# A change to a kernel

A Trainium2 kernel in raw Bass. Each change is traced through the code before it is run; then its result is given, and at the end why.

## The inputs

From the reference program:

~~~python
D_MODEL = 1024
BATCH = 1
SEQ = 256
DEPTH = 1
CHUNK = 64
D_POOL = D_MODEL // 2
POOL_WINDOWS = (2, 4, 8, 16)
POOL_GROUPS = len(POOL_WINDOWS)
POOL_GROUP_DIM = D_POOL // POOL_GROUPS
D_CONV = D_MODEL // 2
CONV_WIDTH = 3
D_IN = D_POOL + 3 * D_CONV + 2 * D_MODEL
N_KEYS = 128
N_EXPERTS = N_KEYS * N_KEYS
PEER_HEADS = 8
PEER_QUERY_DIM = 256
PEER_HALF = PEER_QUERY_DIM // 2
PEER_TOPK = 16
PEER_TOKEN_BLOCK = 128
RMS_EPS = 1e-6
HEAD_DIM = 64
MIX_WIDTH = D_MODEL
RWKV_WIDTH = MIX_WIDTH // 2
MOBA_WIDTH = MIX_WIDTH - RWKV_WIDTH
RWKV_HEADS = RWKV_WIDTH // HEAD_DIM
MOBA_HEADS = MOBA_WIDTH // HEAD_DIM
DECAY_LORA = max(32, int(round(1.8 * D_MODEL ** 0.5 / 32)) * 32)
AAA_LORA = max(32, int(round(1.8 * D_MODEL ** 0.5 / 32)) * 32)
GATE_LORA = max(32, int(round(0.6 * D_MODEL ** 0.8 / 32)) * 32)
RWKV_LN_EPS = 64e-5
RWKV_PROJ = 3 * RWKV_WIDTH + DECAY_LORA + AAA_LORA + GATE_LORA
MOBA_PROJ = 3 * MOBA_WIDTH
IN_COLS = RWKV_PROJ + MOBA_PROJ
TOP_K = 4
def setup_inputs(seed=0):
    out = dict(first_inputs(seed))
    for name, value in second_inputs(seed + 1).items():
        if name != "x":
            out[name + "_2"] = value
    return out
def setup_inputs(seed=0):
    import zlib
    import numpy as np
    out = dict(_drawn_inputs(seed))
    spreads = {}
    factors = {'pool_scale': 2.718,
     'norm1_g_2': 3.817,
     'rwkv_w_up_2': 8.0,
     'rwkv_k_k_2': 36.216,
     'rwkv_k_a_2': 3.604,
     'rwkv_ln_g_2': 38.848,
     'rwkv_ln_b_2': 64.0,
     'q_norm_g_2': 6.982,
     'k_norm_g_2': 7.706,
     'b_router_2': 45.304,
     'b_gate_up_2': 64.0,
     'b_down_2': 190.288,
     'norm2_g_2': 8.0}
    for name, (base, spread) in spreads.items():
        noise = np.random.default_rng([zlib.crc32(name.encode()), seed]).standard_normal(out[name].shape)
        drawn = base * np.exp(spread * noise) if base else spread * noise
        out[name] = __import__('jax').numpy.asarray(drawn.astype(out[name].dtype))
    for name, factor in factors.items():
        out[name] = (out[name] * factor).astype(out[name].dtype)
    return out
~~~

## The kernel

This version passes the check below. Parts that the changes do not touch are left out, as marked.

~~~python
from contextlib import ExitStack
import numpy as np
import concourse.bass as bass
from concourse import mybir
F32 = mybir.dt.float32
U32 = mybir.dt.uint32
I32 = mybir.dt.int32
ALU = mybir.AluOpType
ACT = mybir.ActivationFunctionType
AX_X = mybir.AxisListType.X
P = 128
D = 1024
T = 256
TT = T // P
KD = D // P
CW = 256
# ... lines 17 to 31 left out
NH = 8
HD = 64
CL = 32
NC = T // CL
LN_EPS = 64e-5
NE = 32
TOPE = 4
CAP = 64
# ... lines 40 to 45 left out
MBANK = ((4, 5), (6, 7))
V_BANK = (4, 5)
GRAM_BANK = (4, 0)
FG_BANK = (4, 5, 2, 3)
Y_BANK = (0, 1, 4, 5)
# ... lines 51 to 76 left out
    for tt in range(TT):
# ... lines 78 to 125 left out
    at = {"sum": 0, "norm": 1, "gain": 2, "norm1": 3, "xn": 4, "xres": 5, "turn": 6, "msq": 20, "msum": 21, "rms": 22, "qk": 23, "mscore0": 24, "soft": 26,
          "exp": 27, "prob0": 28, "prob1": 28, "mturn0": 30, "mturn1": 31, "att": 33,
          "mixl": 23, "loin": 24, "lora": 26, "sigw": 27, "scan": 29, "mixk": 29, "ksum": 31, "kn": 31, "exps": 32, "mixr": 32,
          "kmod": 33, "rkk": 34, "bonus": 35, "gup": 36, "mixv": 36, "kk": 37, "tilde": 38, "bon": 39, "tok": 40,
          "gram0": 42, "gram1": 43, "nt": 44, "aff": 40, "z1": 64, "wu": 65, "phi0": 71, "phi1": 72, "q2": 78, "yp": 79,
          "ys": 82, "ln1": 88, "ln2": 90, "ln3": 91, "tn0": 99, "tn1": 100, "norm2": 100, "route": 104, "wr": 8, "more": 8}
# ... lines 132 to 190 left out
def build(nc, xd, stream, colsd, matsd, rowsd, badad, expert_uv, w_gate_up, w_down, bias_moe, out):
    with ExitStack() as ctx:
        def sb(name, shape, dt=F32):
            return ctx.enter_context(nc.sbuf_tensor(name, shape, dt))
        def sem(name):
            return ctx.enter_context(nc.semaphore(name))
        ring = sb("ring", [P, SLOTS, CHUNK])
        xres = sb("xres", [P, TT, D])
        gates_mats = sb("gates_mats", [P, 2 * D + N_MATS])
        gates = gates_mats[:, 0:2 * D].rearrange("p (a d) -> p a d", a=2)
        mats = gates_mats[:, 2 * D:2 * D + N_MATS]
        cols = sb("cols", [P, N_COLS])
        modcols = sb("modcols", [P, 4, KD])
        evcols = sb("evcols", [P, 2, KD])
        ident = sb("ident", [P, P])
        ones = sb("ones", [P, P])
        headblk = sb("headblk", [P, P])
        mask_st = sb("mask_st", [P, 2, CL])
        mask_ts = sb("mask_ts", [P, CL])
        ident_c = sb("ident_c", [P, CL])
        ident2 = sb("ident2", [P, HD])
        late = sb("late", [P, 2 * P])
        before = late[:, 0:P]
        iota_slot = late[:, P:2 * P]
        peer_w = sb("peer_w", [P, 1, 4])
        iota16 = sb("iota16", [P, TOPK])
        iota_e = sb("iota_e", [P, NE + 1])
        bias_of = sb("bias_of", [P, CAP])
        brow_r = sb("brow_r", [P, NE])
        stat = sb("stat", [P, 16])
        picks = sb("picks", [P, TT, NE])
        AR = 24256
        arena = sb("arena", [P, AR])
        psum = ctx.enter_context(nc.psum_tensor("psum", [P, 8, 512], F32))
# ... lines 225 to 256 left out
        S = area(4096, TT, HP, NK)
# ... lines 258 to 269 left out
        peer_i = area(19904, TT, HK).bitcast(U32)
        peer_h = late[:].rearrange("p (a k) -> p a k", a=TT)
        ada_sum = area(0, 2, 4, CW)
        brow = gates_mats[:, 512:2048].rearrange("p (i c) -> p i c", i=N_PARTS)
# ... lines 274 to 279 stand in the diff
        full_ts = peer_g[:, 0, :]
        def tiles(at0, at1, *dims):
            return [area(at0, *dims), area(at1, *dims)]
        xn3 = tiles(0, 17536, D)
# ... lines 284 to 291 left out
        sc = [area(7168, NH, P), area(17536, NH, T)]
# ... lines 293 to 303 left out
        gg = tiles(14208, 13312, 4, P)
        bon = tiles(14720, 13824, 4, P)
        bt = tiles(15232, 14336, 4, P)
        kt_ = tiles(15744, 14848, 4, P)
        ar = tiles(16256, 15360, 4, 2, P)
        restart = tiles(0, 11024, P)
        tok = tiles(3584, 3072, 4, W2)
        wu = tiles(5632, 5120, NH, P)
        gr = tiles(6656, 6144, 2, NH, 2 * CL)
        nts = tiles(7680, 7168, NH, CL)
        si = tiles(7936, 7424, NH, 2, CL)
        pw_t = tiles(8448, 7936, NH, CL)
        az = tiles(8704, 8192, NH, 2, HD)
        phi = tiles(11776, 11264, P // CL, 4, HD)
        qt = tiles(9728, 9216, 4, P)
        yT = tiles(15232, 14336, 4, P)
        dn = tiles(5632, 7168, 4, P)
        dsq = tiles(6144, 7680, 4, P)
        drs = tiles(6656, 8192, 4, P)
        ga_t = tiles(7680, 6656, 512)
        state_a = [mats[:, 256 * i:256 * i + 256].rearrange("p (a b) -> p a b", a=4) for i in range(2)]
        states = [area(256 * i, 4, HD) for i in range(3)] + [state_a[0], state_a[1], state_a[0], area(16896, 4, HD),
                                                            area(20096, 4, HD)]
# ... lines 327 to 353 left out
        shifted_col = peer_g[:, 0, 4 * NC:4 * NC + 15].unsqueeze(2)
# ... lines 355 to 362 left out
        vec_step = sem("vec_step")
# ... lines 364 to 425 left out
        tok_mm = sem("tok_mm")
        tok_ready = sem("tok_ready")
# ... lines 428 to 443 left out
        st_out = sem("st_out")
        ys_mm = sem("ys_mm")
        ys_out = sem("ys_out")
        ln_mm = sem("ln_mm")
        ln_sq = sem("ln_sq")
        ln_norm = sem("ln_norm")
        y_done = sem("y_done")
# ... lines 451 to 509 left out
            return ((NE - 1) * E_PAIRS + q) % PLACES
        def further_passes(eng, work):
            eng.wait_ge(count_ready, 1)
            count = eng.value_load(most_i[0:1, 0:1], min_val=0, max_val=T)
            with eng.If(count > CAP):
# ... lines 515 to 520 stand in the diff
            for tt in range(TT):
                sp.dma_start(xres[:, tt, :], xd[tt * P:(tt + 1) * P, :]).then_inc(loaded_x[tt], 16)
            sp.dma_start(cols[:], colsd).then_inc(loaded_c, 16)
            held = {}
# ... lines 525 to 576 left out
        def _(pool):
# ... lines 578 to 597 left out
            make(pool.memset(stat[:, 6:7], EPS))
            make(pool.memset(stat[:, 7:8], LN_EPS))
# ... lines 600 to 633 left out
        def _(act):
            norms = [0]
            def deviation(tt, to=2):
                norms[0] += 1
                act.wait_ge(ms_ready, norms[0])
                act.activation(stat[:, to + tt:to + tt + 1], stat[:, tt:tt + 1], ACT.Sqrt).then_inc(std_ready, 1)
            def tile_turned(n, dst, tt, banks, scale=None, bias=None):
                for j in range(2):
                    act.wait_ge(turned[n], 2 * tt + j + 1)
                    ts = slice(tt * P, (tt + 1) * P)
                    src = psum[:, banks[j], :].rearrange("p (a t) -> p a t", a=4)
                    if scale is None:
                        act.copy(dst[:, 4 * j:4 * j + 4, ts], src).then_inc(hT_ready[n], 4)
                    else:
                        for i in range(4):
                            k = 4 * j + i
                            act.activation(dst[:, k, ts], src[:, i, :], ACT.Identity, scale=scale(k),
                                           bias=bias(k)).then_inc(hT_ready[n], 1)
# ... lines 652 to 655 left out
            for k in range(KD):
                act.wait_ge(turned[0], k // 2 + 1)
                act.activation(hT[:, k, :], psum[:, 4 + k // 2, k % 2 * T:k % 2 * T + T], ACT.Copy,
                               scale=col("g_mix", k)).then_inc(hT_ready[0], 1)
# ... lines 660 to 663 left out
            act.dma_start(brow_r[:], rowsd[:, 2 * D:2 * D + NE].to_broadcast([P, NE])).then_inc(loaded_p, 16)
            act.wait_ge(consts, 1)
            def modulation(i):
                act.wait_ge(mod_mm, i + 1)
                part = ADA_PARTS[i]
                if part in (2, 5):
                    for h in range(2):
                        if part == 2:
                            act.copy(gates[:, 0, 512 * h:512 * h + 512], psum[:, 2 + h, :]).then_inc(mod_out, 1)
                        else:
                            rows = slice(CAP * h, CAP * h + CAP)
# ... lines 675 to 679 left out
            for n in range(N_Z):
# ... lines 681 to 688 left out
                if n == 6:
                    act.wait_ge(p_ready, 1)
                    act.dma_start(gffn, rowsd[:, 0:D].to_broadcast([P, D])).then_inc(loaded_rows, 16)
                if 0 < ADA_AT.get(n, 0) < 5:
                    modulation(ADA_AT[n] - 1)
                if ADA_AT.get(n) == 4:
                    act.wait_ge(group_mm, 1)
                    for g in range(POOL_G):
                        act.activation(aT[:, g, :], psum[:, GROUP_BANK[g], (g % 2) * T:(g % 2) * T + T], ACT.Copy,
                                       scale=col("pool_scale", g)).then_inc(a_ready, 1)
# ... lines 699 to 718 left out
            def gate_exp(g):
                act.wait_ge(exp_in, g + 1)
                tt, h, n = GROUPS[g]
                at = slice(h * TOPK, (h + n) * TOPK)
                act.activation(peer_g[:, tt, at], peer_g[:, tt, at], ACT.Exp).then_inc(exp_out, 1)
            def weight(c):
# ... lines 725 to 731 left out
                act.activation(peer_w[:, 0, c % 4:c % 4 + 1], one, ACT.Copy,
                               scale=peer_g[:, tt, k:k + 1]).then_inc(weight_step, 1)
# ... lines 734 to 736 left out
                act.activation(diag[:, c % 4, :], ident2[:], ACT.Copy,
                               scale=peer_w[:, 0, c % 4:c % 4 + 1]).then_inc(diag_ready, 1)
            def attention(tt):
                a, b = tt * P, (tt + 1) * P
                nk = tt + 1
                B0, B1 = MBANK[tt]
                for q, dst in enumerate((mq[tt], mk[:, :, a:b], mv[:, tt, :].rearrange("p (a t) -> p a t", a=4))):
                    yield "mb%d.1" % (2 * q + 1)
                    act.wait_ge(chunk_done, AT["mb", MB_ORDER[2 * q + 1], tt] + 1)
# ... lines 746 to 751 stand in the diff
                act.activation(mrs[tt], mrs[tt], ACT.Exp, scale=-0.5).then_inc(m_norm, 1)
                yield "exp"
                act.wait_ge(mexp_in, tt + 1)
                for h in range(NH):
                    act.activation(sc[tt][:, h, :], sc[tt][:, h, :], ACT.Exp, scale=float(HD) ** -0.5,
                                   bias=mx[:, 0, h:h + 1], accum_out=mx[:, 1, h:h + 1]).then_inc(mexp_out, 1)
# ... lines 758 to 766 left out
            def mixer(tt):
# ... lines 768 to 773 left out
                for j in range(1 if tt else 2):
                    act.wait_ge(turned[2], 2 * tt + j + 1)
                    src = psum[:, j, :].rearrange("p (a t) -> p a t", a=4)
                    for i in range(4):
                        k = 4 * j + i
                        act.activation(hT3[tt][:, k, :], src[:, i, :], ACT.Identity, scale=evcols[:, 0, k:k + 1],
                                       bias=modcols[:, 0, k:k + 1]).then_inc(hT_ready[2], 1)
# ... lines 781 to 785 left out
                        act.copy(pt[tt][:, 2 * i:2 * i + 4, 1:], src).then_inc(rw_out, 1)
                    else:
                        act.copy(pt[tt][0:LAST, 14, 1:], src[0:LAST, 2, :])
                        act.copy(pt[tt][:, 12:14, 1:], src[:, 0:2, :]).then_inc(rw_out, 1)
# ... lines 790 to 795 stand in the diff
                act.activation(ps[tt][0:LAST, 14, :], ps[tt][0:LAST, 14, :], ACT.Sigmoid).then_inc(lora_in, 1)
                yield "rw3.1"
                columns(1)
                yield "sigw"
                for i, dst, bias in ((0, wd[tt], "w0"), (1, aa[tt], "a0")):
                    act.wait_ge(lora_mm, 3 * tt + i + 1)
                    for c in range(4):
                        act.activation(dst[:, c, :], psum[:, i, c * P:(c + 1) * P], ACT.Sigmoid,
                                       bias=col(bias, c)).then_inc(sig_out, 1)
# ... lines 805 to 810 stand in the diff
                act.activation(t1[tt], t1[tt], ACT.Exp, scale=-0.5).then_inc(knorm_out, 1)
                c = float(np.exp(-0.5))
                act.wait_ge(log_ready, tt + 1)
                act.activation(bt[tt], pc[tt], ACT.Exp, scale=c).then_inc(dec_out, 1)
                act.wait_ge(dec_out, 3 * tt + 1)
                act.activation(pc[tt], pc[tt], ACT.Exp, scale=-c).then_inc(dec_out, 1)
                act.activation(wd[tt], wd[tt], ACT.Exp, scale=-c).then_inc(dec_out, 1)
# ... lines 818 to 821 left out
                act.copy(gg[tt], psum[:, 2, :].rearrange("p (a t) -> p a t", a=4)).then_inc(sig_out, 1)
                yield "tok"
                for i in range(0, 4, 2):
                    act.wait_ge(tok_mm, 4 * tt + i + 1)
                    dst = tok[tt][:, i, :].rearrange("p (h c) -> p h c", h=NH) if i else az[tt][:, :, 0, :]
                    act.copy(dst, psum[:, i, :].rearrange("p (h c) -> p h c", h=NH)).then_inc(tok_ready, 1)
                for lv in range(1, 5):
                    yield "pow%d" % lv
# ... lines 830 to 841 stand in the diff
                    if m:
                        yield "norm2"
                        deviation(tt)
                    yield "tn%d" % m
# ... lines 846 to 854 left out
            act.dma_start(gfin, rowsd[:, D:2 * D].to_broadcast([P, D])).then_inc(loaded_rows, 16)
# ... lines 856 to 875 left out
            act.wait_ge(ys_mm, 2 * TT)
            act.copy(gmoe, gmoe_first).then_inc(gmoe_moved, 1)
            act.wait_ge(exp_in, len(GROUPS) + 1)
            act.activation(eqe, eqe, ACT.Exp).then_inc(exp_out, 1)
# ... lines 880 to 882 left out
            def experts(p):
                front(p * (NE + 1))
                with act.Fori(0, NE) as e:
# ... lines 886 to 888 left out
                    act.activation(sg, ag, ACT.Sigmoid, scale=ALPHA).then_inc(sg_ready, 1)
# ... lines 890 to 897 left out
        def _(dve):
            steps = [0]
            def ordered(ins):
                steps[0] += 1
                ins.then_inc(vec_step, 1)
                dve.wait_ge(vec_step, steps[0])
            norms = [0]
            def norm(tt, dst, src):
                norms[0] += 1
                dve.tensor_tensor_reduce(dst, src, src, 1.0 / D, EPS, ALU.mult, ALU.add,
                                         stat[:, tt:tt + 1]).then_inc(ms_ready, 1)
                dve.wait_ge(std_ready, norms[0])
                ordered(dve.reciprocal(stat[:, 4 + tt:5 + tt], stat[:, 2 + tt:3 + tt]))
                dve.wait_ge(ms_ready, norms[0])
            def scaled(tt, dst, src):
                return dve.tensor_scalar(dst, src, stat[:, 4 + tt:5 + tt], None, ALU.mult)
# ... lines 914 to 918 left out
            for tt in range(TT):
                dve.wait_ge(loaded_x[tt], 16)
                dve.tensor_tensor_reduce(xn[:, tt, :], xres[:, tt, :], xres[:, tt, :], 1.0 / D, EPS, ALU.mult, ALU.add,
                                         stat[:, tt:tt + 1]).then_inc(ms_ready, 1)
# ... lines 923 to 932 left out
            for g in range(POOL_G):
                dve.tensor_scalar(few[:, g, :], few[:, g, :], float(2 << g), None, ALU.min).then_inc(vec_step, 1)
            steps[0] += POOL_G
            dve.wait_ge(vec_step, steps[0])
            ordered(dve.reciprocal(few, few))
            dve.tensor_scalar(bias_of[NE:2 * NE], bias_of[NE:2 * NE], -float(NE), None, ALU.add).then_inc(vec_step, 1)
# ... lines 939 to 941 left out
            def ada_part(i):
# ... lines 943 to 948 left out
                for k in range(KD):
                    for a, b in runs:
# ... lines 951 to 957 left out
                        if k < KD - 1:
                            ins.then_inc(vec_step, 1)
# ... lines 960 to 962 left out
                    if k < KD - 1:
                        dve.wait_ge(vec_step, steps[0])
# ... lines 965 to 976 left out
            dve.tensor_tensor(pT[:, 0:4:2, :], q_a[:, 0:4:2, 16:], cnt[:, 0:4:2, :], ALU.mult).then_inc(vec_step, 1)
# ... lines 978 to 986 left out
            for t in range(4):
                dve.tensor_scalar(cT[:, t, :], cv[:, t, 0:T], col("conv_w", t), None, ALU.mult).then_inc(vec_step, 1)
            steps[0] += 4
            dve.wait_ge(vec_step, steps[0])
            for w in (1, 2):
                for t in range(4):
                    dve.scalar_tensor_tensor(cT[:, t, :], cv[:, t, w:w + T], col("conv_w", 4 * w + t), cT[:, t, :],
                                             ALU.mult, ALU.add).then_inc(vec_step, 1)
                steps[0] += 4
                dve.wait_ge(vec_step, steps[0])
# ... lines 997 to 1008 left out
            def gated(tt, ks):
                ts = slice(tt * P, (tt + 1) * P)
                for k in ks:
# ... lines 1012 to 1015 left out
                    dve.tensor_tensor(ga, ab[:, 0, :], ga, ALU.mult).then_inc(vec_step, 1)
                    steps[0] += 1
                    ordered(dve.tensor_tensor(gb, ab[:, 1, :], gb, ALU.mult))
                    dve.tensor_tensor(mT[:, k, ts], ga, gb, ALU.add).then_inc(m_ready, 1)
# ... lines 1020 to 1039 left out
            dve.tensor_tensor(ident2[:], ident[:, 0:HD], ident[:, HD:P], ALU.add).then_inc(gate_made, 1)
# ... lines 1041 to 1043 left out
            def step(n, op):
                for i in range(n):
                    op(i).then_inc(vec_step, 1)
                steps[0] += n
                dve.wait_ge(vec_step, steps[0])
# ... lines 1049 to 1138 left out
            def bank4(bank):
                return psum[:, bank, :].rearrange("p (a t) -> p a t", a=4)
            def attention(tt):
# ... lines 1142 to 1168 left out
                dve.tensor_scalar(mx[:, 0, :], mx[:, 0, :], -float(HD) ** -0.5, None, ALU.mult).then_inc(mexp_in, 1)
                for par in range(2):
                    yield "prob%d" % par
                    hs = slice(4 * par, 4 * par + 4)
                    dve.wait_ge(mexp_out, NH * tt + 4 * par + 4)
# ... lines 1174 to 1177 left out
            def mixer(tt):
# ... lines 1179 to 1190 left out
                dve.tensor_tensor(x[:, 0:512], x[:, 0:512], psum[:, 6 * tt, :], ALU.add).then_inc(vec_step, 1)
                for i in range(2):
                    rows, o = slice(64 * i, 64 * i + 64), 64 * (1 - i)
                    dve.tensor_tensor(x[rows, 512:], x[rows, 512:], psum[o:o + 64, 6 * tt + 1, :],
                                      ALU.add).then_inc(vec_step, 1)
                steps[0] += 3
                dve.wait_ge(vec_step, steps[0])
# ... lines 1198 to 1211 left out
                dve.scalar_tensor_tensor(one(0), one(8), one(10), stat[:, 6:7], ALU.mult, ALU.add).then_inc(ms_ready, 1)
# ... lines 1213 to 1243 left out
                differences(12, 14).then_inc(vec_step, 1)
# ... lines 1245 to 1255 left out
                for c in range(4):
                    dve.tensor_scalar(kk[tt][:, c, :], k[:, c, :], col("k_k", c), None, ALU.mult).then_inc(vec_step, 1)
                steps[0] += 4
                dve.wait_ge(vec_step, steps[0])
# ... lines 1260 to 1262 left out
                for c in range(4):
                    dve.tensor_tensor_scan(pc[tt][:, c, :], restart[tt], wd[tt][:, c, :], 0.0, ALU.mult,
                                           ALU.add).then_inc(vec_step, 1)
                steps[0] += 4
                dve.wait_ge(vec_step, steps[0])
# ... lines 1268 to 1270 left out
                dve.tensor_scalar(t1[tt], bank4(0), 1e-24, None, ALU.max).then_inc(kn_in, 1)
# ... lines 1272 to 1279 left out
                for c in range(4):
                    dve.tensor_scalar(t2[tt][:, c, :], aa[tt][:, c, :], -1.0, col("k_a", c), ALU.add,
                                      ALU.mult).then_inc(vec_step, 1)
                steps[0] += 4
                dve.wait_ge(vec_step, steps[0])
# ... lines 1285 to 1295 left out
                if tt == 0:
                    dve.tensor_copy(shifted_col[:, 0:14], p_[:, 0:14, P:PT1]).then_inc(vec_step, 1)
                    steps[0] += 1
# ... lines 1299 to 1306 left out
                dve.tensor_tensor(bt[tt], bt[tt], aa[tt], ALU.mult).then_inc(vec_step, 1)
                steps[0] += 1
                dve.wait_ge(dec_out, 3 * tt + 3)
                dve.tensor_copy(pl[:, :, 4 * tt:4 * tt + 4], pc[tt][:, :, CL - 1:P:CL]).then_inc(vec_step, 1)
                steps[0] += 1
                dve.scalar_tensor_tensor(ar[tt][:, :, 0, :], kk[tt], -1.0, wd[tt], ALU.mult, ALU.mult).then_inc(vec_step, 1)
                steps[0] += 1
                ordered(dve.tensor_tensor(ar[tt][:, :, 1, :], r, pc[tt], ALU.mult))
                yield "bon"
                dve.wait_ge(bon_mm, tt + 1)
                dve.tensor_tensor(bon[tt], bank4(1), v, ALU.mult).then_inc(tilde, 1)
# ... lines 1318 to 1322 left out
                for c in range(4):
                    dve.scalar_tensor_tensor(bon[tt][:, c, :], bon[tt][:, c, :], col("ln_b", c), gg[tt][:, c, :], ALU.add,
                                             ALU.mult).then_inc(vec_step, 1)
                steps[0] += 4
                dve.wait_ge(vec_step, steps[0])
                for c in range(4):
                    dve.tensor_scalar(gg[tt][:, c, :], gg[tt][:, c, :], col("ln_g", c), None,
# ... lines 1330 to 1338 stand in the diff
                    src = psum[:, GRAM_BANK[i]:GRAM_BANK[i] + 2, 0:2 * P].rearrange("p b (c x) -> p b c x", c=4)
                    mask = mask_st[:].rearrange("p a t -> p (a t)").unsqueeze(1).unsqueeze(1)
                    dve.tensor_tensor(gr[tt][:, i, :, :].rearrange("p (c b) x -> p b c x", b=2), src,
                                      mask.to_broadcast([P, 2, 4, 2 * CL]), ALU.mult).then_inc(gram_out, 1)
                yield "nt"
                dve.wait_ge(gram_out, 2 * tt + 1)
                sh = [P, NH, CL]
                dve.tensor_tensor(si[tt][:, :, 1, :], gr[tt][:, 0, :, 0:CL], ident_c[:].unsqueeze(1).to_broadcast(sh),
                                  ALU.add).then_inc(nt_out, 1)
                dve.wait_ge(nt_mm, tt + 1)
                dve.tensor_tensor(nts[tt].rearrange("p (c b) t -> p b c t", b=2),
                                  psum[:, 2:4, 0:P].rearrange("p b (c t) -> p b c t", c=4),
                                  mask_ts[:].unsqueeze(1).unsqueeze(1).to_broadcast([P, 2, 4, CL]),
                                  ALU.mult).then_inc(nt_out, 1)
                for lv in range(1, 6):
# ... lines 1354 to 1356 left out
                    out = psum[:, 0, 0:NH * w].rearrange("p (h t) -> p h t", h=NH)
# ... lines 1358 to 1364 left out
                dve.tensor_copy(az[tt][:, :, 1, :], psum[:, 0, :].rearrange("p (h c) -> p h c", h=NH)).then_inc(wu_out, 1)
                yield "wu"
                for q in range(2):
                    dve.wait_ge(wu_mm, 3 * tt + q + 2)
                    dve.tensor_copy(wu[tt][:, 4 * q:4 * q + 4, :], bank4(1 + q)).then_inc(wu_out, 1)
                for j, b0 in enumerate(FG_BANK[0::2]):
                    yield "phi%d" % j
                    dve.wait_ge(fg_mm, 4 * tt + 4)
                    f = psum[:, b0:b0 + 2, 0:T].rearrange("p b (c j) -> p b c j", c=4)
# ... lines 1374 to 1383 stand in the diff
                    if g < NC - 1:
                        dve.wait_ge(st_mm, g + 1)
                        dve.tensor_tensor(states[g + 1], psum[:, FG_BANK[c], T:2 * T].rearrange("p (a i) -> p a i", a=4),
                                          pl[:, :, g:g + 1].to_broadcast([P, 4, HD]), ALU.mult).then_inc(st_out, 1)
                    if c == 2:
# ... lines 1389 to 1414 stand in the diff
                    cs = slice(2 * m * CW, 2 * (m + 1) * CW)
                    ordered(dve.tensor_tensor(ga_t[tt], psum[:, OUT_BANK[tt] + m, :], gates[:, 0, cs], ALU.mult))
                    dve.tensor_tensor(xres[:, tt, cs], xres[:, tt, cs], ga_t[tt], ALU.add).then_inc(xn_ready[3], 1)
                    dve.wait_ge(xn_ready[3], 2 * tt + m + 1)
# ... lines 1419 to 1424 left out
                ordered(dve.scalar_tensor_tensor(lg[:, tt, :], psum[:, 3, 0:NE], stat[:, 4 + tt:5 + tt], brow_r[:],
# ... lines 1426 to 1456 left out
            def router_weights():
                ordered(dve.tensor_reduce(most, psum[:, 6, TT * NE:TT * NE + NE], AX_X, ALU.max))
                dve.tensor_copy(most_i, most).then_inc(count_ready, 1)
                sh = [P, TT, NE]
                dve.tensor_tensor(eqe, lg, top8[:, :, 0:1].to_broadcast(sh), ALU.subtract).then_inc(exp_in, 1)
                dve.wait_ge(exp_out, len(GROUPS) + 1)
                ordered(dve.tensor_tensor(wts, eqe, picks[:], ALU.mult))
                ordered(dve.tensor_reduce(wsum[:, 0, :], wts, AX_X, ALU.add))
                ordered(dve.reciprocal(wsum[:, 1, :], wsum[:, 0, :]))
                ordered(dve.tensor_tensor(wts, wts, wsum[:, 1, :].unsqueeze(2).to_broadcast(sh), ALU.mult))
# ... lines 1467 to 1472 left out
            def front_out(f):
# ... lines 1474 to 1477 left out
                sc_ = evcols[:, 1, :].rearrange("p (h j) -> p j h", h=2).unsqueeze(3).to_broadcast(sh4)
                sf_ = modcols[:, 2, :].rearrange("p (h j) -> p j h", h=2).unsqueeze(3).to_broadcast(sh4)
# ... lines 1480 to 1524 left out
        def _(pe):
# ... lines 1526 to 1540 left out
            def idle_products(n, bank, blocks=4):
                for _ in range(n):
                    pe.matmul(psum[:, bank, 0:blocks * P].rearrange("p (a c) -> p a c", a=blocks), ident[:],
                              ones[:].unsqueeze(1).to_broadcast([P, blocks, P]), start=True, stop=True)
# ... lines 1545 to 1604 left out
            def branches(tt, ks):
                ts = slice(tt * P, (tt + 1) * P)
# ... lines 1607 to 1640 left out
            def query_block(u, i):
                m, tt = UNITS[u]
                n = C_Q + 2 * m + i // 2
                cs, ts = slice(i % 2 * P, (i % 2 + 1) * P), slice(tt * P, (tt + 1) * P)
# ... lines 1645 to 1704 left out
            def attention(tt):
                nkt = tt + 1
                B0, B1 = MBANK[tt]
                for p, i in enumerate(MB_ORDER):
                    n = AT["mb", i, tt]
                    half = psum[:, MBANK[tt][p // 2] if p < 4 else V_BANK[tt], (p % 2) * CW:(p % 2 + 1) * CW]
# ... lines 1711 to 1770 left out
            def mixer(tt):
# ... lines 1772 to 1782 left out
                for p, i in enumerate(RW_ORDER):
                    n = AT["rw", i, tt]
                    half = psum[:, 2 + p // 2 % 2, (p % 2) * CW:(p % 2 + 1) * CW]
# ... lines 1786 to 1839 left out
                for i, src in enumerate((ar[tt][:, :, 0, :], bt[tt], kt_[tt], ps[tt][:, 8:12, :])):
                    for c in range(4):
                        last = pe.transpose(psum[:, i, c * P:(c + 1) * P], src[:, c, :], ident[:])
                    last.then_inc(tok_mm, 1)
                def chunk_rows(ch):
                    return slice(CL * ch, CL * ch + CL)
                for i, src in enumerate((bt[tt], kt_[tt])):
# ... lines 1847 to 1851 left out
                    if i:
                        pe.wait_ge(tok_ready, 4 * tt + 4)
                    for c in range(4):
                        for ch in range(P // CL):
                            ts = chunk_rows(ch)
# ... lines 1857 to 1863 left out
                for c in range(4):
                    for ch in range(P // CL):
                        ts = chunk_rows(ch)
# ... lines 1867 to 1871 left out
                def within(bank, lhs, rhs, w):
                    for h in range(NH):
                        b, at = bank + h * w // W2, h * w % W2
                        for ch in range(P // CL):
                            ts = chunk_rows(ch)
# ... lines 1877 to 1881 left out
                for lv in range(1, 6):
# ... lines 1883 to 1891 left out
                    if lv < 5:
                        within(2, s_src, lambda ts, h: t_src[ts, h, :], CL).then_inc(pt_mm, 1)
# ... lines 1894 to 1897 left out
                def heads_of(t):
                    return t.rearrange("p (h c) -> p h c", h=NH)
                v_tok = heads_of(tok[tt][:, 3, :])
                yield "z1"
                pe.wait_ge(ix_out, 4 * tt + 4)
                within(0, gr[tt][:, 1, :, 0:CL], lambda ts, h: v_tok[ts, h, :], HD).then_inc(wu_mm, 1)
                yield "wu"
                pe.wait_ge(wu_out, 3 * tt + 1)
                for h in range(NH):
                    for ch in range(P // CL):
                        ts = chunk_rows(ch)
                        last = pe.matmul(psum[ts, 1 + h // 4, h % 4 * P:h % 4 * P + P], si[tt][ts, h, 1, :],
                                         az[tt][ts, h, :, :], start=True, stop=True)
                    if h % 4 == 3:
                        last.then_inc(wu_mm, 1)
                for c in range(4):
                    yield "fg%d" % c
                    pe.wait_ge(wu_out, 3 * tt + 3)
                    for i in range(3):
                        for ch in range(P // CL):
                            rows = slice(CL * ch, CL * ch + CL)
                            for par in range(2):
                                h = 2 * c + par
                                hs = slice(h * HD, (h + 1) * HD)
                                x, y = ((wu[tt][rows, h, 0:HD], tok[tt][rows, 1, hs]),
                                        (tok[tt][rows, 1, hs], wu[tt][rows, h, HD:P]),
                                        (tok[tt][rows, 2, hs], tok[tt][rows, 3, hs]))[i]
                                at = (T if i else 0) + c * HD
                                last = pe.matmul(psum[HD * par:HD * par + HD, FG_BANK[ch], at:at + HD], x, y, start=(c == 0 and i == 0),
# ... lines 1927 to 1929 left out
                def by_chunk(off, lhs, rhs, first):
                    for c in range(4):
                        for ch in range(P // CL):
                            ts = chunk_rows(ch)
                            for par in range(2):
                                last = pe.matmul(psum[HD * par:HD * par + HD, Y_BANK[ch], off + c * CL:off + (c + 1) * CL],
                                                 lhs[ts, 2 * c + par, :], rhs[ts, 2 * c + par, :],
                                                 start=first(c), stop=False, skip_group_check=True)
                    return last
                for ch in range(P // CL):
                    yield "st%d" % ch
                    g = tt * (P // CL) + ch
                    if g < NC - 1:
                        pe.wait_ge(fg_out, 2 * tt + ch // 2 + 1)
                        if g:
                            pe.wait_ge(st_out, g)
                        for c in range(4):
                            for par in range(2):
                                rows = slice(HD * par, HD * par + HD)
                                at = T + c * HD
                                last = pe.matmul(psum[rows, FG_BANK[ch], at:at + HD], phi[tt][rows, ch, c, :],
                                                 states[g][rows, c, :], start=False, stop=True, skip_group_check=True)
                        last.then_inc(st_mm, 1)
                    if ch == 2:
                        yield "q2"
                        by_chunk(0, wu[tt][:, :, 0:HD], gr[tt][:, 0, :, CL:], lambda c: c == 0)
                        yield "yp"
                        by_chunk(P, v_tok, gr[tt][:, 1, :, CL:], lambda c: False)
                        by_chunk(P, wu[tt][:, :, HD:P], gr[tt][:, 0, :, CL:], lambda c: False).then_inc(yp_mm, 1)
                yield "ys"
                pe.wait_ge(q2_out, 2 * tt + 2)
                for ch in range(P // CL):
                    if tt * (P // CL) + ch:
                        pe.wait_ge(st_out, tt * (P // CL) + ch)
                    ts = chunk_rows(ch)
                    for c in range(4):
                        for par in range(2):
                            rows = slice(HD * par, HD * par + HD)
                            last = pe.matmul(psum[rows, Y_BANK[ch], P + c * CL:P + (c + 1) * CL],
                                             states[tt * (P // CL) + ch][rows, c, :], qt[tt][rows, c, ts],
# ... lines 1970 to 1990 stand in the diff
                    last.then_inc(chunk_done, 1)
                for m in range(2):
                    yield "tn%d" % m
                    if tt and m:
                        idle_products(1, 2, 2)
# ... lines 1996 to 2000 left out
                if tt:
# ... lines 2002 to 2005 left out
                    pe.matmul(psum[:, 6, NE:3 * NE].rearrange("p (a e) -> p a e", a=2), ones[:],
                              picks[:, 0:1, :].to_broadcast([P, 2, NE]), start=True, stop=False, skip_group_check=True)
# ... lines 2008 to 2016 left out
            def output(tt):
                for n in range(N_O2):
                    yield "om%d" % n
                    chunk(AT["o2", n, tt])
                    if n == 0:
# ... lines 2022 to 2027 stand in the diff
                                  skip_group_check=True)
            first = [started(attention(0)), started(mixer(0)), started(output(0))]
            for c in range(PICKS):
                weighted(c)
# ... lines 2032 to 2043 left out
            idle_products(1, 7)
# ... lines 2045 to 2058 left out
            def biases(f):
                pe.wait_ge(sel_ready, f + 1)
                for i, h in ((0, 0), (1, 1), (2, 0), (0, 1), (1, 0), (2, 1)):
                    rows, half = slice(NE * i, NE * i + NE), slice(CAP * h, CAP * h + CAP)
                    pe.matmul(psum[half, (0, 1, 5)[i], :], sel_e[rows], bmoe[rows, h * 512:h * 512 + 512],
# ... lines 2064 to 2218 left out
~~~

## The check

Each version is built for the chip and then run in the instruction-level simulator with its race detector on. The run must end, and the outputs must be finite and agree with the reference within bounds. A version can fail by a data race, a semaphore race, a deadlock, NaN or inf, wrong values, a read of memory that it has not written, or a refusal by the build. The simulator fills memory that was never written with NaN and refuses most reads of bytes that still belong to an earlier tile.

## Change 1, to the kernel above

~~~diff
--- before.py
+++ after.py
@@ -274,6 +274,7 @@
         rows_of = [area(20160 + CHUNK * i, 2, D) for i in range(OWN)]
         rows_of += [ring[:, i, :].rearrange("p (u d) -> p u d", u=2) for i in G_SLOTS]
         stat_c = sb("stat_c", [P, KD])
+        v_mean = sb("v_mean", [P, NH])
         gsm = sb("gsm", [P, 4, HEADS])
         peer_g = sb("peer_g", [P, TT, HK])
         full_st = area(19656, 2, P)
@@ -515,6 +516,10 @@
                 with eng.Fori(1, PASSES) as p:
                     with eng.If(count > p * CAP):
                         work(p)
+        def token_half(t, j):
+            return t[:, :, HD * j:HD * j + HD].rearrange("p c (s t) -> p s c t", s=2)
+        def y_half(j, at):
+            return psum[:, Y_BANK[2 * j]:Y_BANK[2 * j] + 2, at:at + P].rearrange("p s (c t) -> p s c t", c=4)
         block = ctx.enter_context(nc.Block())
         @block.sync
         def _(sp):
@@ -746,6 +751,7 @@
                     bank = MBANK[tt][q] if q < 2 else V_BANK[tt]
                     act.copy(dst, psum[:, bank, :].rearrange("p (a t) -> p a t", a=4)).then_inc(mb_out, 1)
                 yield "rms"
+                act.preload_act_table_set("natural_log_exp_and_others")
                 act.wait_ge(msum_mm, tt + 1)
                 act.activation(mrs[tt], psum[:, B0:B0 + 2, :], ACT.Ln, scale=1.0 / HD, bias=stat[:, 6:7]).then_inc(m_norm, 1)
                 act.wait_ge(m_norm, 2 * tt + 1)
@@ -790,6 +796,7 @@
                 yield "rw1.1"
                 columns(0)
                 yield "loin"
+                act.preload_act_table_set("sigmoid_and_others")
                 act.wait_ge(ps_ready, tt + 1)
                 act.activation(ps[tt][0:64, 12, :], ps[tt][0:64, 12, :], ACT.Tanh).then_inc(lora_in, 1)
                 act.activation(ps[tt][:, 13, :], ps[tt][:, 13, :], ACT.Sigmoid).then_inc(lora_in, 1)
@@ -805,6 +812,7 @@
                 yield "rw5.1"
                 columns(2)
                 yield "exps"
+                act.preload_act_table_set("natural_log_exp_and_others")
                 act.wait_ge(kn_in, tt + 1)
                 act.activation(t1[tt], t1[tt], ACT.Ln).then_inc(knorm_out, 1)
                 act.wait_ge(knorm_out, 2 * tt + 1)
@@ -830,12 +838,19 @@
                     dst = (nts, pw_t)[lv % 2][tt]
                     act.wait_ge(pt_mm, 4 * tt + lv)
                     act.copy(dst, psum[:, 2, 0:T].rearrange("p (h t) -> p h t", h=NH)).then_inc(pt_out, 1)
+                yield "ys"
+                for j in range(2):
+                    act.wait_ge(ys_mm, 2 * tt + j + 1)
+                    act.activation(token_half(dsq[tt], j), y_half(j, P), ACT.Square).then_inc(ln_sq, 1)
                 yield "ln2"
-                act.wait_ge(ln_mm, 2 * tt + 2)
-                act.activation(drs[tt], psum[:, 2, :].rearrange("p (a t) -> p a t", a=4), ACT.Ln, scale=1.0 / HD,
-                               bias=stat[:, 7:8]).then_inc(ln_norm, 1)
-                act.wait_ge(ln_norm, 2 * tt + 1)
-                act.activation(drs[tt], drs[tt], ACT.Exp, scale=-0.5).then_inc(ln_norm, 1)
+                act.preload_act_table_set("natural_log_exp_and_others")
+                for j in range(2):
+                    rs = drs[tt][:, :, HD * j:HD * j + HD]
+                    act.wait_ge(ln_mm, 2 * tt + j + 1)
+                    act.activation(rs, psum[:, 2 + j, 0:T].rearrange("p (a t) -> p a t", a=4), ACT.Ln,
+                                   scale=1.0 / HD, bias=stat[:, 7:8]).then_inc(ln_norm, 1)
+                    act.wait_ge(ln_norm, 4 * tt + 2 * j + 1)
+                    act.activation(rs, rs, ACT.Exp, scale=-0.5).then_inc(ln_norm, 1)
                 if tt:
                     act.dma_start(bmoe[0:3 * NE], bias_moe).then_inc(loaded_b, 16)
                 for m in range(2):
@@ -1330,9 +1345,14 @@
                                       ALU.mult).then_inc(vec_step, 1)
                 steps[0] += 4
                 yield "tok"
-                for i in (1, 3):
-                    dve.wait_ge(tok_mm, 4 * tt + i + 1)
-                    dve.tensor_copy(tok[tt][:, i, :], psum[:, i, :]).then_inc(tok_ready, 1)
+                dve.wait_ge(tok_mm, 4 * tt + 2)
+                dve.tensor_copy(tok[tt][:, 1, :], psum[:, 1, :]).then_inc(tok_ready, 1)
+                dve.wait_ge(tok_mm, 4 * tt + 4)
+                v_in = psum[:, 3, :].rearrange("p (h c) -> p h c", h=NH)
+                ordered(dve.tensor_reduce(v_mean[:], v_in, AX_X, ALU.add))
+                dve.scalar_tensor_tensor(tok[tt][:, 3, :].rearrange("p (h c) -> p h c", h=NH),
+                                         v_mean[:].unsqueeze(2).to_broadcast([P, NH, HD]), -1.0 / HD, v_in,
+                                         ALU.mult, ALU.add).then_inc(tok_ready, 1)
                 for i in range(2):
                     yield "gram%d" % i
                     dve.wait_ge(gram_mm, 2 * tt + i + 1)
@@ -1374,10 +1394,6 @@
                     dve.tensor_tensor(phi[tt][:, 2 * j:2 * j + 2, :, :], f,
                                       ident2[:].unsqueeze(1).unsqueeze(1).to_broadcast([P, 2, 4, HD]),
                                       ALU.add).then_inc(fg_out, 1)
-                def half(t, j):
-                    return t[:, :, HD * j:HD * j + HD].rearrange("p c (s t) -> p s c t", s=2)
-                def y_half(j, at):
-                    return psum[:, Y_BANK[2 * j]:Y_BANK[2 * j] + 2, at:at + P].rearrange("p s (c t) -> p s c t", c=4)
                 for c in range(P // CL):
                     yield "st%d" % c
                     g = tt * (P // CL) + c
@@ -1389,26 +1405,20 @@
                         yield "yp"
                         dve.wait_ge(yp_mm, tt + 1)
                         for j in range(2):
-                            dve.tensor_tensor(half(qt[tt], j), y_half(j, 0), half(ar[tt][:, :, 1, :], j),
+                            dve.tensor_tensor(token_half(qt[tt], j), y_half(j, 0), token_half(ar[tt][:, :, 1, :], j),
                                               ALU.add).then_inc(q2_out, 1)
                 yield "ys"
                 for j in range(2):
                     dve.wait_ge(ys_mm, 2 * tt + j + 1)
-                    dve.tensor_copy(half(yT[tt], j), y_half(j, P)).then_inc(ys_out, 1)
-                yield "ln1"
-                dve.wait_ge(ys_out, 2 * tt + 2)
-                dve.wait_ge(ln_mm, 2 * tt + 1)
-                ordered(dve.scalar_tensor_tensor(dn[tt], bank4(0), -1.0 / HD, yT[tt], ALU.mult, ALU.add))
-                dve.tensor_tensor(dsq[tt], dn[tt], dn[tt], ALU.mult).then_inc(ln_sq, 1)
-                dve.wait_ge(vec_step, steps[0])
-                dve.tensor_tensor(dn[tt], dn[tt], gg[tt], ALU.mult).then_inc(vec_step, 1)
-                steps[0] += 1
+                    dve.wait_ge(ln_sq, 2 * tt + j + 1)
+                    dve.tensor_tensor(token_half(dn[tt], j), y_half(j, P), token_half(gg[tt], j), ALU.mult).then_inc(ys_out, 1)
                 yield "ln3"
-                dve.wait_ge(ln_norm, 2 * tt + 2)
-                dve.wait_ge(vec_step, steps[0])
-                dve.wait_ge(ln_sq, tt + 1)
-                ordered(dve.tensor_tensor(dn[tt], dn[tt], drs[tt], ALU.mult))
-                dve.tensor_tensor(yT[tt], dn[tt], bon[tt], ALU.add).then_inc(y_done, 1)
+                for j in range(2):
+                    ts = slice(HD * j, HD * j + HD)
+                    dve.wait_ge(ys_out, 2 * tt + j + 1)
+                    dve.wait_ge(ln_norm, 4 * tt + 2 * j + 2)
+                    ordered(dve.tensor_tensor(dn[tt][:, :, ts], dn[tt][:, :, ts], drs[tt][:, :, ts], ALU.mult))
+                    dve.tensor_tensor(yT[tt][:, :, ts], dn[tt][:, :, ts], bon[tt][:, :, ts], ALU.add).then_inc(y_done, 1)
                 for m in range(N_O2 // 2):
                     yield "or%d" % (2 * m + 1)
                     dve.wait_ge(chunk_done, AT["o2", 2 * m + 1, tt] + 1)
@@ -1970,21 +1980,19 @@
                                              start=False, stop=True, skip_group_check=True)
                     if ch % 2:
                         last.then_inc(ys_mm, 1)
-                yield "ln1"
-                pe.wait_ge(ys_out, 2 * tt + 2)
-                pe.matmul(psum[:, 0, :], headblk[:], yT[tt].rearrange("p a t -> p (a t)"), start=True,
-                          stop=True).then_inc(ln_mm, 1)
                 yield "ln2"
-                if tt:
-                    idle_products(1, 1, 2)
-                pe.wait_ge(ln_sq, tt + 1)
-                pe.matmul(psum[:, 2, :], headblk[:], dsq[tt].rearrange("p a t -> p (a t)"), start=True,
-                          stop=True).then_inc(ln_mm, 1)
+                for j in range(2):
+                    ts = slice(HD * j, HD * j + HD)
+                    pe.wait_ge(ln_sq, 2 * tt + j + 1)
+                    if j and tt == 0:
+                        pe.wait_ge(st_out, P // CL)
+                    pe.matmul(psum[:, 2 + j, 0:T].rearrange("p (a t) -> p a t", a=4), headblk[:], dsq[tt][:, :, ts],
+                              start=True, stop=True).then_inc(ln_mm, 1)
                 for n in range(N_O2):
                     yield "or%d" % n
                     if tt and n == 0:
                         idle_products(3, 1)
-                    pe.wait_ge(y_done, tt + 1)
+                    pe.wait_ge(y_done, 2 * tt + 2)
                     for k in range(4):
                         last = pe.matmul(psum[:, OUT_BANK[tt] + n // 2, (n % 2) * CW:(n % 2 + 1) * CW], yT[tt][:, k, :],
                                          wide(AT["o2", n, tt])[:, k, :], start=False, stop=(k == 3), skip_group_check=True)
@@ -2022,6 +2030,7 @@
                         pe.wait_ge(ym_ready, tt + 1)
                         if tt == 0:
                             pe.wait_ge(ys_out, 2)
+                            pe.wait_ge(ln_sq, 2)
                     for k in range(4):
                         pe.matmul(psum[:, OUT_BANK[tt] + n // 2, (n % 2) * CW:(n % 2 + 1) * CW], ymT[tt][:, k, :],
                                   wide(AT["o2", n, tt])[:, 4 + k, :], start=(n % 2 == 0 and k == 0), stop=False,
~~~

### Trace

1. The diff hunk by hunk.
 - `v_mean`, [P, 8] fp32 in SBUF, is new.
 - `half` becomes `token_half`. It and `y_half` move to build level.
 - ACT gains four `preload_act_table_set` calls (rms, loin, exps, ln2).
 - ACT gains a "ys" stage: Square from banks `Y_BANK` to `dsq`, two `ln_sq` increments per tile. Its "ln2" stage splits into halves on banks 2 and 3, four `ln_norm` increments per tile.
 - DVE "tok" centres v through `v_mean`, still two `tok_ready` increments.
 - DVE "ys" writes `dn` = y * gg. "ln1" goes. "ln3" is halved, with two `y_done` increments per tile.
 - PE loses "ln1", its wait on `ys_out` and one idle product. "ln2" writes banks 2 and 3. "or" waits for `y_done` 2tt+2.
 - PE "om" for tile 0 gains `wait_ge(ln_sq, 2)`.

2. Is dropping the mean sound? y is linear in v along the value index of each head: z1, wu, the third fg product and yp all carry `v_tok` columns, and the state transitions act on the key side. Centring 64 values of v per head makes the mean of y over the head zero. The bonus uses `bank4(1)` times the untransposed v, which stays uncentred. Before the change, `dn` was y minus its mean, times gg, times rs, plus bon. Now it is y*gg*rs+bon with a zero mean. The values agree up to rounding.

3. Operands of the centring. The reduce reads PSUM bank 3 as [P, 8, 64] into [P, 8]. The `scalar_tensor_tensor` takes `v_mean` from SBUF and `v_in` from PSUM, so one tensor input is in PSUM, as the PSUM page of the Trainium skill allows. `ordered` puts a wait between write and read. `tok_mm` >= 4tt+4 means all four transposes are done. ACT reads banks 0 and 2 meanwhile, so there is no shared bank. `tok_ready` still reaches 4 and 8.

4. Does dn*gg see the finished gg? The four gg writes raise `steps[0]` by 4 without a wait, and "ln1" with its `vec_step` wait is gone. The new `ordered(dve.tensor_reduce(...))` in "tok" waits for the whole count, these four included. Closed by that line.

5. Shapes. `token_half` gives [P, 2, 4, 32]. `y_half(0, P)` gives banks 0-1 and `y_half(1, P)` banks 4-5, each [P, 2, 4, 32]. They match. Square, Ln and Exp are ACT functions, and fp32 goes to SBUF.

6. Arena overlaps, in words. `dsq[0]` 6144-6656 and `dn[0]` 5632-6144 lie on `wu[0]` 5632-6656. `wu[0]` is last read by PE in "q2" and "yp", issued before "ys". `ys_mm` rises on later matmuls, and the TensorE page says matmuls complete in program order. `drs[0]` 6656-7168 lies on `gr[0]`, read last in "yp". Tile 1: `dsq[1]` 7680-8192 lies on `si[1]` and `pw_t[1]`, `dn[1]` 7168-7680 on `nts[1]` and `si[1]`, `drs[1]` 8192-8704 on `az[1]`. All are read by PE before "ys". ACT and DVE both wait on `ys_mm` first. These close.

7. ACT and DVE reading the same y banks. ACT's Square j=0 reads banks 0-1. DVE waits `ln_sq` 2tt+j+1 before reading them. While DVE reads 0-1, ACT may read 4-5. No collision.

8. Bank 3 in "ln2". It is `FG_BANK[3]`, whose columns 256-511 DVE reads for states[4] in tile 0. PE waits `st_out` >= 4 when j=1 and tt=0. Bank 2 holds the source of states[3], and "ys" with ch=3 already waited `st_out` >= 3. In tile 1, g=7 makes no state, and ch=3 waited `st_out` >= 7. The phi reads of banks 2-3 are covered by `fg_out` 2tt+2. This closes.

9. Counts. `ln_norm`, tile 0: Ln gives 1, wait 1, Exp 2, Ln 3, wait 3, Exp 4. DVE waits 2 and 4. Tile 1: waits 5 and 7 on ACT, 6 and 8 on DVE. `ln_sq` runs 1..4 and `ln_mm` 1..4 with matching waits. `y_done` 2 and 4 match 2tt+2. "om" for tile 0 waits `ln_sq` 2, which ACT raises from `ys_mm` 2, already implied by the old `ys_out` 2 wait. No cycle.

10. Waits that went with the removed blocks. Old PE "ln1" had `pe.wait_ge(ys_out, 2 * tt + 2)`. It told PE that DVE had finished reading banks 0, 1, 4 and 5. Now PE after "ys" waits only `ln_sq` 2tt+1 and 2tt+2, raised by ACT. Which PE write to a y bank comes before another DVE wait?
 - Tile 0: "or" n=0 waits `y_done` >= 2 before its matmuls, and the idle product there has `if tt`. "om" waits `ys_out` 2. Covered.
 - Tile 1: the idle product in "ln2" was removed, but "or0" keeps `if tt and n == 0: idle_products(3, 1)`, before `pe.wait_ge(y_done, 2 * tt + 2)`.

11. Tracing tile 1. `idle_products(3, 1)` issues three start=True matmuls into `psum[:, 1, 0:512]`, all 128 partitions. DVE reads bank 1 in `dve.tensor_tensor(token_half(dn[tt], 0), y_half(0, P), ...)`, banks 0-1 columns 128-255, after `ys_mm` >= 3 and `ln_sq` >= 3. That read raises `ys_out` to 3. PE at this point knows `ln_sq` >= 4, that is, ACT has squared both halves. ACT does not wait for DVE between: its "ys" waits are on `ys_mm` alone. So ACT can finish both squares while DVE has not run the j=0 product, and PE can go through "ln2" into the idle products. If the write lands first, y is replaced by a sum of ones; if together, it is a same-bank collision, which the PSUM page treats as an error.

12. Could another wait order them? "om" for tile 1 waits `ym_ready` 2. In `at` the stage `att` sits at 33, "ys" at 82, so that signal likely comes from work before "ys"; and tile 0 needed an explicit `ys_out` wait beside `ym_ready`. Weight loads come from SP and say nothing of DVE. `q2_out` and `st_out` precede the DVE "ys" read. The unprinted stages between could hold a further wait on DVE, but no printed line gives one; `y_done` comes after the idle products.

13. Remaining places. The table preloads: the sigmoid set has tanh and sigmoid, and the log set has ln and exp, per the ScalarE page. Square is not named there among its fillers, but the build places loads before each activation that needs one. `v_mean` adds 32 bytes per partition, and the total cannot be formed. `v_mean` rewritten in tile 1 is DVE after DVE, with many waits between.

14. Weighing. Values, counts, shapes and overlaps hold. The fault found is the lost `ys_out` wait: in tile 1, PE's idle products into bank 1 and DVE's read of y in bank 1 have no order. A detector working on ordering reports this on any schedule, though real timing might put DVE first. The remaining doubt is an unprinted wait between. Forecast: a data race on PSUM bank 1.

Verdict before the run: it fails with a data race (chance of passing: 27 in 100).

### Result

The version failed with a data race.

~~~text
PsumBankConflict: PSUM bank conflict (core 0): PE WRITE(psum) and the earlier DVE READ(psum) both use PSUM bank 1, partitions 0-31, and nothing orders them: the earlier instruction is DVE instruction #1361 and engine PE is only synchronized with DVE instructions through #1360.
Prior Instruction I-5887 : DVE TensorTensor wait:S[ln_sq]>=3 out=[dt.float32@arena_set+7168:[[24256, 128], [32, 2], [128, 4], [1, 32]]] in=[dt.float32@psum_set+128:[[4096, 128], [512, 2], [1, 128]], dt.float32@arena_set+13312:[[24256, 128], [32, 2], [128, 4], [1, 32]]] op=AluOpType.mult  update:S[ys_out]++1
Current Instruction I-10656 :  PE Matmult out=[dt.float32@psum_set+512:[[4096, 128], [1, 512]]] in=[dt.float32@ones_set:[[128, 128], [0, 4], [1, 128]], dt.float32@ident_set:[[128, 128], [1, 128]]] start_tensor_calc=True stop_tensor_calc=True tile_size=(128, 128) tile_position=(0, 0) 
~~~

## Trying a fix

Steps 10 and 11 found it. I-10656 is the `idle_products(3, 1)` write to bank 1 in tile 1. I-5887, DVE #1361, is the unfinished `y_half(0, P)` read. PE must wait for `ys_out` before "or0"; after "ln2" also covers banks 4 and 5.

~~~diff
--- before.py
+++ after.py
@@ -1989,4 +1989,5 @@
                     pe.matmul(psum[:, 2 + j, 0:T].rearrange("p (a t) -> p a t", a=4), headblk[:], dsq[tt][:, :, ts],
                               start=True, stop=True).then_inc(ln_mm, 1)
+                pe.wait_ge(ys_out, 2 * tt + 2)
                 for n in range(N_O2):
                     yield "or%d" % n
~~~

Count 4 of `ys_out` in tile 1 follows both DVE products, so the idle writes come after both y reads. Those products need only `ys_mm`, `ln_sq` and earlier DVE work, so no cycle appears. No count or space changes. The remaining risk is a second conflict that the first hid, such as an unprinted PE stage writing a y bank between "ys" and the new wait, or an undiscovered fault in later stages. Chance of passing: 82 in 100.

The patched version passed the check.

The run confirms that this wait orders the pair in the simulator (the patched version was not run on a chip). It cures the fault and keeps the whole change. Bank 1 needs only `ys_out` >= 3; waiting for 4 gives up any overlap of the idle products with the j=1 product on banks 4 and 5. In tile 0 the printed "or" matmuls have no need of the wait, since `y_done` >= 2 follows; whether a left-out PE stage between the two waits relies on it cannot be told. The message shows the read of I-5887 only as earlier and unordered; it does not show it "unfinished". No other printed place needs mending.

## Why change 1 failed

Two engines that touch one PSUM bank and quadrant need an order between them, reads included; this is the rule of the PSUM page. By that page a chip overlapping them raises `PSUM_COLLISION` and may read wrong data, and an early write would replace y (chip not run). Before the change, `pe.wait_ge(ys_out, 2 * tt + 2)` in PE's "ln1" stood ahead of the same idle products. The change removed that wait and had ACT raise `ln_sq` in place of DVE, so in tile 1 PE reached them with no wait that covers DVE's product on banks 0 and 1.

The trace in hindsight. The forecast was right; steps 10 and 11 decided it.

Step 10, "waits only `ln_sq` 2tt+1 and 2tt+2": in tile 0 PE also meets `pe.wait_ge(st_out, P // CL)`, which is 4; tile 1 is as stated.

Step 11, "replaced by a sum of ones": `ident` times `ones` gives exactly 1 in each element.

Step 12 rested on left-out lines for `ym_ready`; the message settles that nothing orders the pair. The patched version settles, for the simulator, the doubts on centring, arena overlaps, counts and table preloads, as it keeps them all. The step 6 areas recount correctly, but only within one tile.

To carry over. When a change removes a stage or hands a semaphore from one engine to another, list every later PSUM write that relied on the removed wait, filler matmuls included, and check that the remaining waits still cover each other engine's reads and writes in the same bank and quadrant.
